# A change to a kernel

A Trainium2 kernel in raw Bass. Each change is traced through the code before it is run; then its result is given, and at the end why.

## The inputs

From the reference program:

~~~python
D_MODEL = 2048
BATCH = 1
SEQ = 256
DEPTH = 2
MIX_WIDTH = D_MODEL
HEAD_DIM = 128
ATTN_WIDTH = MIX_WIDTH // 2
N_HEADS = ATTN_WIDTH // HEAD_DIM
POOL_WIDTH = MIX_WIDTH - ATTN_WIDTH
POOL_WINDOWS = (2, 4, 8, 16)
N_POOL_GROUPS = len(POOL_WINDOWS)
POOL_GROUP = POOL_WIDTH // N_POOL_GROUPS
IN_WIDTH = 3 * ATTN_WIDTH + POOL_WIDTH
DILATED_CONFIGS = ((128, 1), (512, 4), (2048, 16))
Q_BLOCK = 64
ROPE_DIM = HEAD_DIM // 4
ROPE_THETA = 500000.0
D_FF = 4 * D_MODEL
EPS = 1e-6
NEG_BIG = -1e30
kernel_name = "hybrid_dilated_attn_multiscale_pool_encoder"
_drawn_inputs = setup_inputs
def setup_inputs(seed: int = 0) -> dict:
    key = jax.random.key(seed)
    ks = jax.random.split(key, 16)
    f32 = jnp.float32
    def gain(k, n):
        return 1.0 + 0.05 * jax.random.normal(k, (DEPTH, n), f32)
    x = jax.random.normal(ks[0], (BATCH, SEQ, D_MODEL), f32)
    positions = jnp.broadcast_to(jnp.arange(SEQ, dtype=jnp.int32), (BATCH, SEQ))
    return {
        "x": x,
        "positions": positions,
        "g_mix_pre": gain(ks[1], D_MODEL),
        "w_in": jax.random.normal(ks[2], (DEPTH, D_MODEL, IN_WIDTH), f32) * D_MODEL ** -0.5,
        "g_attn_out": gain(ks[3], ATTN_WIDTH),
        "w_pool": jax.random.normal(ks[4], (DEPTH, N_POOL_GROUPS, POOL_GROUP, POOL_GROUP), f32) * POOL_GROUP ** -0.5,
        "pool_scale": 1.0 + 0.1 * jax.random.normal(ks[5], (DEPTH, POOL_WIDTH), f32),
        "g_pool_out": gain(ks[6], POOL_WIDTH),
        "w_out": jax.random.normal(ks[7], (DEPTH, MIX_WIDTH, D_MODEL), f32) * MIX_WIDTH ** -0.5,
        "g_mix_post": gain(ks[8], D_MODEL),
        "g_ffn_pre": gain(ks[9], D_MODEL),
        "w_up": jax.random.normal(ks[10], (DEPTH, D_MODEL, D_FF), f32) * D_MODEL ** -0.5,
        "w_down": jax.random.normal(ks[11], (DEPTH, D_FF, D_MODEL), f32) * D_FF ** -0.5,
        "g_ffn_post": gain(ks[12], D_MODEL),
    }
def setup_inputs(seed=0):
    import zlib
    import numpy as np
    out = dict(_drawn_inputs(seed))
    spreads = {}
    factors = {}
    for name, (base, spread) in spreads.items():
        noise = np.random.default_rng([zlib.crc32(name.encode()), seed]).standard_normal(out[name].shape)
        drawn = base * np.exp(spread * noise) if base else spread * noise
        out[name] = __import__('jax').numpy.asarray(drawn.astype(out[name].dtype))
    for name, factor in factors.items():
        out[name] = (out[name] * factor).astype(out[name].dtype)
    return out
~~~

## The kernel

This version passes the check below. Parts that the changes do not touch are left out, as marked.

~~~python
import numpy as np
import concourse.bass as bass
from concourse import mybir
F32 = mybir.dt.float32
F32R = mybir.dt.float32r
I32 = mybir.dt.int32
ALU = mybir.AluOpType
ACT = mybir.ActivationFunctionType
AX = mybir.AxisListType
P = 128
D = 2048
SEQ = 256
DEPTH = 2
T = SEQ // P
HALF_W = D // 2
HEADS = HALF_W // 128
WINDOWS = (2, 4, 8, 16)
GROUP = HALF_W // len(WINDOWS)
D_FF = 4 * D
ROPE = 32
# ... lines 21 to 23 left out
CH = 512
KT = D // P
PAIRS = 4
FF_GROUPS = D_FF // D
UNITS_A = 8
CHUNKS = D // CH
# ... lines 30 to 45 left out
SQ_H2 = 12
SQ_F = 20
SQ_LAYER = 28
# ... lines 49 to 61 left out
EDGE = max(WINDOWS) // 2
RING = 2 * PAIRS
# ... lines 64 to 69 left out
SEVEN_AT = (0, PAIRS, RING, RING + PAIRS)
# ... lines 71 to 73 left out
def seven_no(l, g, j, n):
    return ((l * WIDE_LAYER) + g * 2 + j) * len(SEVEN_AT) + n
# ... lines 76 to 82 left out
def build(nc, x_in, positions, g_mix_pre, w_in, g_attn_out, w_pool, pool_scale, g_pool_out,
          w_out, g_mix_post, g_ffn_pre, w_up, w_down, g_ffn_post, out):
    top = [((nc.sbuf_base + 31) // 32) * 32]
    def region(nbytes):
        at = top[0]
        top[0] += (nbytes + 31) // 32 * 32
        assert top[0] <= nc.sbuf_usable_end, top[0]
        return at
    def at(name, shape, dtype, offset):
        return nc.alloc_sbuf_tensor_at(name, shape, dtype, offset=offset)
    def own(name, shape, dtype=F32):
        return at(name, shape, dtype, region(4 * int(np.prod(shape[1:]))))
    r_x = region(4 * T * D)
    x = at("x", [P, T, D], F32, r_x)
    kept_sums = at("kept_sums", [P, T, SHARED, CH], F32, r_x)
    x_kept = nc.dram_tensor("x_kept", (DEPTH, T, P, D), F32, kind="Internal").ap()
    raw = own("raw", [P, RAW, 2 * CH])
    w_hi = own("w_hi", [P, RING, 2 * CH], F32R)
    w_lo = own("w_lo", [P, RING, 2 * CH], F32R)
    r_h = region(2 * 4 * KT * SEQ)
# ... lines 103 to 110 left out
    r_f = region(2 * 4 * KT * SEQ)
    f_hi = at("f_hi", [P, KT, SEQ], F32R, r_f)
    f_lo = at("f_lo", [P, KT, SEQ], F32R, r_f + 4 * KT * SEQ)
    wp_hi = at("wp_hi", [P, len(WINDOWS) * 2, GROUP], F32R, r_f)
    wp_lo = at("wp_lo", [P, len(WINDOWS) * 2, GROUP], F32R, r_f + 4 * (KT + 8) * SEQ)
# ... lines 116 to 122 left out
    r_acc = region(4 * T * D)
    acc = at("acc", [P, T, D], F32, r_acc)
    pooled_all = at("pooled_all", [P, 2 * len(WINDOWS), SEQ], F32, r_acc)
    pooled_hi = at("pooled_hi", [P, 2 * len(WINDOWS), SEQ], F32R, r_acc)
    tmp_i = at("tmp_i", [P, T, SEQ], I32, r_acc + 4 * D)
    tmp = [at(f"tmp{n}", [P, T, SEQ], F32, r_acc + 4 * D + 2048 * (n + 1)) for n in range(3)]
    r_qkv = region(4 * 6 * T * CH)
    assert r_qkv == r_acc + 4 * T * D
    proj = at("proj", [P, UNITS_A, T, CH], F32, r_acc + 4 * D)
    r_pooled = r_acc + 4 * D + 4 * 6 * T * CH
    pooled = at("pooled", [P, 2 * len(WINDOWS), SEQ], F32, r_pooled)
    pooled_lo = at("pooled_lo", [P, 2 * len(WINDOWS), SEQ], F32R, r_pooled)
    junk = at("junk", [P, CH], F32, r_qkv + 4 * T * CH)
    h_f = at("h_f", [P, T, 4, P], F32, r_qkv + 8 * T * CH)
    act_f = at("act_f", [P, T, CH], F32, r_qkv)
    r_post = region(4 * D)
    post_row = at("post_row", [P, D], F32, r_post)
    w_pool_s = at("w_pool_s", [P, len(WINDOWS) * 2, GROUP], F32, r_post)
    r_xg = region(4 * XG_SLOTS * CH)
# ... lines 142 to 158 stand in the diff
    gains_half = own("gains_half", [P, 3, DEPTH + 1, KT // 2])
    gain = own("gain", [P, G_LAYER])
    cos_t = own("cos_t", [P, T, ROPE // 2])
    sin_t = own("sin_t", [P, T, ROPE // 2])
    pos_i = own("pos_i", [P, T], I32)
    ss_x = own("ss_x", [P, T, CHUNKS])
    ss_post = own("ss_post", [P, T, CHUNKS])
    mean_sq = own("mean_sq", [P, 12])
    rstd = own("rstd", [P, 12])
    neg_max = own("neg_max", [P, HEADS, T])
    den = own("den", [P, HEADS, T])
    rden = own("rden", [P, HEADS, T])
    minus_half = own("minus_half", [P, 2])
    minus_one = own("minus_one", [P, 1])
    ones = own("ones", [P, 1])
    warm = own("warm", [P, 1])
    rt = [own(f"rt{n}", [P, T, ROPE // 2]) for n in range(6)]
    rt_i = own("rt_i", [P, T, ROPE // 2], I32)
    pos_f = own("pos_f", [P, T])
    freq = own("freq", [P, ROPE // 2])
# ... lines 179 to 181 left out
    t_bank = [nc.alloc_psum_tensor(f"t_bank{n}", [P, CH], F32) for n in range(2)]
    o_bank = nc.alloc_psum_tensor("o_bank", [P, CH], F32)
    ssa_bank = nc.alloc_psum_tensor("ssa_bank", [P, CH], F32)
    sem = nc.alloc_semaphore
# ... lines 186 to 203 left out
    sq_done, mean_ready, rstd_ready = sem("sq_done"), sem("mean_ready"), sem("rstd_ready")
    x_squared = sem("x_squared")
    post_ready, last_ready = sem("post_ready"), sem("last_ready")
    third_done = sem("third_done")
    s_step, s_hi_made, s_lo_made = sem("s_step"), sem("s_hi_made"), sem("s_lo_made")
# ... lines 209 to 214 stand in the diff
                                                         sem("gains_ready"), sem("gain_ready"))
    ident_made, table_step, count_ready, bias_ready = (sem("ident_made"), sem("table_step"),
                                                      sem("count_ready"), sem("bias_ready"))
# ... lines 218 to 252 left out
    with nc.Block() as block:
        @block.sync
        def _(sp):
# ... lines 256 to 284 left out
            def load_group(l, g, last=False):
# ... lines 286 to 292 left out
                low = g * D + HALF_W
# ... lines 294 to 348 left out
            for t in range(T):
                for c in range(CHUNKS):
                    sp.wait_ge(x_ready, 16 * DEPTH + t * CHUNKS + c + 1)
# ... lines 352 to 354 left out
        def _(pe):
            def pair(t, p, hu, half, hi, lo, k0, bank, first, last, result):
                slot = half * PAIRS + p
                begin, end = first and p == 0, last and p == PAIRS - 1
# ... lines 359 to 374 left out
            def unit(hu, result, hi, lo, before=None, tokens_first=False):
                for n in range(4):
                    t, half = (n // 2, n % 2) if tokens_first else (n % 2, n // 2)
# ... lines 378 to 382 left out
            def turned_unit(hu, result, before=None):
                for n in range(4):
                    b, half = n % 2, n // 2
                    if half == 0:
                        pe.wait_ge(acc_free[b], result + 1)
                    for p in range(PAIRS):
# ... lines 389 to 391 left out
                        if b == 0:
                            pe.wait_ge(lo_made, (hu + half) * PAIRS + p + 1 + RAW)
# ... lines 394 to 457 left out
            def first_pair(t, s):
                half, p = s // PAIRS, s % PAIRS
# ... lines 460 to 486 left out
            for l in range(DEPTH):
# ... lines 488 to 564 left out
                def mix_values(c):
# ... lines 566 to 571 left out
                    for e in range(2):
                        h = 2 * c + e
                        pe.wait_ge(tb_free[e], l * 8 + 2 * c + 2)
                        for kt in range(T):
                            mm = pe.matmul(o_bank[:, e * SEQ:(e + 1) * SEQ],
# ... lines 577 to 633 left out
                def turn_f(t):
                    pe.wait_ge(f_ready, l * 32 + t + 1)
                    for j in range(4):
                        tr = pe.transpose(t_bank[t][:, h_cols(j)], act_f[:, t, h_cols(j)],
                                          ident[:, :])
                    tr.then_inc(tb_done[t], 1)
                def three(bank, xh, xl, wh, wl, start, stop):
                    pe.matmul(bank, xh, in_turn(wh), start=start, stop=False)
                    pe.matmul(bank, xh, in_turn(wl), start=False, stop=False)
                    return pe.matmul(bank, xl, in_turn(wh), start=False, stop=stop)
                def bank_free(t, c, j, result):
                    pe.wait_ge(acc_free[t], result + (c if j else 1))
                def seven(g, j, n, hu, result):
                    i = SEVEN_AT[n]
                    no, s0, s1 = seven_no(l, g, j, n), i % RING, i % RING + 1
                    k0, k1 = K_ORDER[i], K_ORDER[i + 1]
                    first, end = n == 0, n == len(SEVEN_AT) - 1
# ... lines 651 to 656 stand in the diff
                    if first and not (isinstance(g, int) and l + g + j == 0):
                        pe.wait_ge(shared_free, shared_done(l, g, j))
                    pe.wait_ge(lo_made, (hu + i // PAIRS) * PAIRS + 2 + RAW)
                    three(ssa_bank[:, :], sh[:, 2, :], sl[:, 2, :], w_hi[:, s0, right],
# ... lines 661 to 667 stand in the diff
                    if first:
# ... lines 669 to 683 stand in the diff
                        if i in SEVEN_AT:
                            seven(g, j, SEVEN_AT.index(i), hu, result)
                        if i - i % 2 in SEVEN_AT:
                            continue
                        pe.wait_ge(lo_made, (hu + i // PAIRS) * PAIRS + i % PAIRS + 1 + RAW)
                        if j == 0:
                            pe.wait_ge(flo_made, l * 32 + g * 8 + kt // 2 + 1)
                        for t in range(T):
                            for c in range(2):
# ... lines 693 to 695 left out
                                mm = three(acc_pair[t][:, c, :], f_hi[:, kt, h_cols(t)],
# ... lines 697 to 700 left out
                                elif i == SLOTS - 1 and t == 0:
                                    mm.then_inc(acc_done, 1)
                                elif i == SLOTS - 1:
                                    mm.then_inc(third_done, 1)
                def group(g, first, last):
                    hu = hu0 + HU_F + g * HU_GROUP
                    r = a0 + ACC_F + g * (2 * CHUNKS)
                    if first:
# ... lines 709 to 718 left out
                    with pe.Fori(2 if first else 0, CHUNKS) as u:
                        turned_unit(hu + u * 2, r + u)
                    def down_last(n, p):
                        if (n, p) in ((2, 3), (3, 2), (3, 3)) and l < DEPTH - 1:
# ... lines 723 to 735 left out
        def _(act):
            def split_hi(hu, half, which=range(PAIRS)):
                for p in which:
                    act.wait_ge(raw_loaded[p], hu * 16 + 16)
                    act.wait_ge(w_used, hu * PAIRS + p + 1)
                    act.copy(w_hi[:, half * PAIRS + p, :], raw[:, p, :]).then_inc(hi_made, 1)
            def side_hi(n, hu, which=range(PAIRS)):
                for p in which:
# ... lines 744 to 746 left out
                    act.copy(w_hi[:, PAIRS + p, :], raw_side[:, p, :]).then_inc(hi_made, 1)
            def h_hi_pair(bank, g, dst):
                for n in range(2):
                    for j in (2 * n, 2 * n + 1):
                        hi = act.mul(dst[:, j, :], bank[:, h_cols(j)],
                                     gain[:, g + j:g + j + 1])
                    hi.then_inc(h_hi_made, 1)
            def stationary_hi(i, dst, slot, k):
                act.wait_ge(xg_ready, i + 1)
                act.copy(dst, xg[:, slot, :].rearrange("p (k n) -> p k n", k=k)).then_inc(st_hi, 1)
            def h_chunks(l, h, which):
                for i in which:
                    t, c = i // CHUNKS, i % CHUNKS
                    act.wait_ge(tb_done[i % 2], l * TB_LAYER + (0, TB_H2)[h] + i // 2 + 1)
                    h_hi_pair(t_bank[i % 2], (G_MIX, G_FFN)[h] + 4 * c,
                              h_hi[:, 4 * c:4 * c + 4, h_cols(t)])
            def h_squares(l, h, t, which=range(CHUNKS)):
                for c in which:
# ... lines 765 to 769 left out
                    if h or i:
                        act.wait_ge(sq_done, l * SQ_LAYER + (0, SQ_H2)[h] + i)
                    act.activation(junk[:, :], x[:, t, c_cols(c)], ACT.Square,
                                   accum_out=ss_x[:, t, c:c + 1]).then_inc(sq_done, 1)
# ... lines 774 to 799 left out
            def h_first(t):
                act.wait_ge(h_f_ready, t + 1)
                act.copy(h_hi[:, 0:4, h_cols(t)], h_f[:, t, :, :]).then_inc(h_hi_made, 2)
# ... lines 803 to 808 left out
            act.copy(warm[:, :], ones[:, :]).then_inc(warm_done, 1)
# ... lines 810 to 833 left out
            for l in range(DEPTH):
# ... lines 835 to 849 left out
                act.copy(rstd_row[:, :], o_bank[:, 0:SEQ]).then_inc(row_ready, 1)
# ... lines 851 to 874 left out
                def y_parts(g):
# ... lines 876 to 884 left out
                    for m in range(2):
                        col = G_POOL + 2 * g + m
                        hi = act.mul(f_hi[:, 8 + 2 * g + m, :],
                                     s_bank[g % 2][:, m * SEQ:(m + 1) * SEQ], gain[:, col:col + 1])
                    hi.then_inc(y_hi_made, 1)
# ... lines 890 to 897 left out
                def take_qk(c):
                    for e in range(2):
                        act.wait_ge(tb_done[e], l * TB_LAYER + TB_QK + 2 * c + 1)
                        act.copy(qk_hi[:, e, :], t_bank[e][:, :]).then_inc(qk_hi_made, 1)
                def exponentials(c):
                    for e in range(2):
                        h = 2 * c + e
                        act.wait_ge(max_ready, l * HEADS + h + 1)
                        for t in range(T):
                            ex = act.activation(probs[:, e, t, :], probs[:, e, t, :], ACT.Exp,
                                                bias=neg_max[:, h, t:t + 1],
# ... lines 909 to 916 left out
                def take_probs_t(c):
                    for e in range(2):
                        act.wait_ge(tb_done[e], l * TB_LAYER + TB_QK + 2 * c + 2)
                        act.copy(probs_t[:, e, :, :],
                                 t_bank[e][:, :].rearrange("p (k n) -> p k n", k=2)
# ... lines 922 to 927 left out
                for c in range(CHUNKS):
# ... lines 929 to 933 left out
                    act.activation(o_sq[:, :], o_bank[:, :], ACT.Square).then_inc(o_squared, 1)
# ... lines 935 to 946 left out
                def post_square(base, n, result, t, c):
                    act.wait_ge(acc_free[t], 1 + result + 1)
                    act.wait_ge(sq_done, l * SQ_LAYER + base + n)
                    act.activation(junk[:, :], acc[:, t, ld(c * CH, CH)], ACT.Square,
                                   accum_out=ss_post[:, t, ld(c, 1)]).then_inc(sq_done, 1)
# ... lines 952 to 970 left out
                def f_chunk_hi(t):
                    act.wait_ge(tb_done[t], l * TB_LAYER + TB_F + 1)
                    act.copy(f_out(f_hi, 0, t), t_bank[t][:, :].rearrange("p (k n) -> p k n", k=4)
                             ).then_inc(fhi_made, 1)
                def turned_hi(g, u, b):
                    act.wait_ge(f_ready, l * 32 + g * 8 + u * 2 + b + 1)
                    act.copy(f_part(f_hi, u, b),
                             act_f[:, b, :].rearrange("p (k n) -> p k n", k=2)
                             ).then_inc(fhi_made, 1)
                def s_rest(g, n):
# ... lines 981 to 992 stand in the diff
                    elif u == 2:
                        split_hi(hu + 2, 0, (0, 1))
# ... lines 995 to 999 left out
                    if (u, 0) in SEVEN_UNIT:
                        split_hi(hu + 3, 1, (0, 1, 2))
                        s_rest(g, SEVEN_UNIT.index((u, 0)))
# ... lines 1003 to 1012 stand in the diff
                        h_first_unit(l, 1, hu)
                        split_hi(hu + 2, 0)
                        f_chunk_hi(0)
                        split_hi(hu + 3, 1, (0, 1, 2))
                        activate(l, 1)
                        split_hi(hu + 3, 1, (3,))
                        f_chunk_hi(1)
# ... lines 1020 to 1025 stand in the diff
                            turned_unit(g, u, hu + u * 2)
                    else:
                        for u in range(CHUNKS):
# ... lines 1029 to 1032 left out
                    seven_hi(g, 0, 2, hu + 10, 0)
                    seven_hi(g, 0, 3, hu + 11, 1)
                    if not last:
                        for n in range(PAIR_HALVES):
                            seven_hi(g, 1, n, hu + 12 + n, n % 2)
                        split_hi(hu + 16, 0)
                        split_hi(hu + 17, 1)
                        return
                    split_hi(hu + 12, 0)
# ... lines 1042 to 1047 stand in the diff
                    act.wait_ge(q_step, 16 * (l + 1))
                    act.dma_start(x[:, 1, :], x_kept[l, 1]).then_inc(x_back[1], 16)
                    r = a0 + ACC_F + g * 8 + CHUNKS
# ... lines 1051 to 1058 left out
                    if l < DEPTH - 1:
# ... lines 1060 to 1066 left out
                    if l < DEPTH - 1:
                        split_hi(hu + HU_GROUP + 1, 1, (0,))
                        h_chunks(l + 1, 0, (3,))
                    act.wait_ge(sq_done, (l + 1) * SQ_LAYER)
# ... lines 1071 to 1075 left out
        def _(dve):
            def split_lo(hu, half, which=range(PAIRS), src=raw):
                for p in which:
                    dve.wait_ge(hi_made, hu * PAIRS + p + 1)
                    slot = half * PAIRS + p
                    dve.tensor_tensor(w_lo[:, slot, :], src[:, p, :],
                                      w_hi[:, slot, :].bitcast(F32), ALU.subtract
                                      ).then_inc(lo_made, 1)
# ... lines 1084 to 1093 left out
            def add_posts(l, h, which):
                for i in which:
# ... lines 1096 to 1105 left out
                    elif (l, i) == (DEPTH, 2 * CHUNKS - 1):
# ... lines 1107 to 1119 left out
            def h_chunks(l, h, which):
                for i in which:
                    t, c = i // CHUNKS, i % CHUNKS
                    g = (G_MIX, G_FFN)[h] + 4 * c
                    for n in range(2):
                        dve.wait_ge(h_hi_made, h_pair(l, h, i) + 2)
                        for j in (2 * n, 2 * n + 1):
                            lo = dve.scalar_tensor_tensor(
# ... lines 1128 to 1143 left out
            def mean_x(l, h, t):
                if h or t == 0:
                    dve.wait_ge(sq_done, l * SQ_LAYER + (0, SQ_H2)[h] + 4 + 4 * t)
# ... lines 1147 to 1167 left out
            dve.memset(gains_d[:, :, DEPTH, :], 0.0).then_inc(setup_done, 1)
            dve.memset(gains_half[:, :, DEPTH, :], 0.0).then_inc(setup_done, 1)
# ... lines 1170 to 1186 left out
            def h_chunk(t, c):
                for n in range(2):
                    dve.wait_ge(h_hi_made, 2 * (2 * c + t) + 2)
                    for j in (2 * n, 2 * n + 1):
                        g = G_MIX + 4 * c + j
                        lo = dve.scalar_tensor_tensor(
# ... lines 1193 to 1226 left out
            def other_gains():
                dve.wait_ge(gains_turned, 2)
                half = KT // 2
# ... lines 1230 to 1235 left out
                def half_rows(n):
                    return ssa_bank[:, (2 + n) * KT:(3 + n) * KT].rearrange("p (l k) -> p l k", l=DEPTH)
                for n in (0, 2):
                    dve.tensor_copy(gains_half[:, n, 0:DEPTH, :], half_rows(n)).then_inc(gains_ready, 1)
                dve.wait_ge(gains_ready, 4)
                dve.tensor_tensor(gains_half[:, 1, 0:DEPTH, :], half_rows(1),
                                  gains_half[:, 2, 0:DEPTH, :], ALU.mult).then_inc(gains_ready, 1)
# ... lines 1243 to 1247 left out
            for l in range(DEPTH):
# ... lines 1249 to 1270 left out
                def turned_u(pos, b):
                    g = 2 * (pos - 1) + b
                    result_stands(dve, b, a0 + pos, hu0 + 2 * pos + 1)
# ... lines 1274 to 1278 left out
                def pool_rows(g):
# ... lines 1280 to 1285 left out
                    lo, hi, now = 0, wide_row, u
                    for n in range(g + 1):
                        near, far = ((1, 0), (1, 1), (2, 2), (4, 4))[n]
                        lo, hi = lo + near, hi - far
                        nxt = u_sum[n % 2]
                        u_do(dve.tensor_tensor(nxt[:, :, lo:hi], now[:, :, lo - near:hi - near],
                                               now[:, :, lo + far:hi + far], ALU.add))
                        now = nxt
                    part = pooled_all[:, 2 * g:2 * g + 2, :]
                    u_do(dve.tensor_tensor(part, now[:, :, EDGE:EDGE + SEQ],
                                           over_count[:, g, None, :].to_broadcast([P, 2, SEQ]),
                                           ALU.mult))
                    dve.tensor_tensor(
                        pooled[:, 2 * g:2 * g + 2, :].rearrange("p k (a n) -> p k n a", a=2),
                        part.rearrange("p k (n a) -> p k n a", a=2),
                        inner.rearrange("p k (n a) -> p k n a", a=2), ALU.subtract
                        ).then_inc(pooled_made, 1)
                def pooled_rest(g):
                    dve.wait_ge(pooled_hi_made, l * 4 + g + 1)
                    dve.tensor_tensor(pooled_lo[:, 2 * g:2 * g + 2, :], pooled[:, 2 * g:2 * g + 2, :],
                                      pooled_hi[:, 2 * g:2 * g + 2, :].bitcast(F32), ALU.subtract
                                      ).then_inc(pooled_ready, 1)
                def pool_weights_lo(g):
                    dve.wait_ge(wp_hi_made, l * 4 + g + 1)
                    dve.tensor_tensor(wp_lo[:, 2 * g:2 * g + 2, :], w_pool_s[:, 2 * g:2 * g + 2, :],
                                      wp_hi[:, 2 * g:2 * g + 2, :].bitcast(F32), ALU.subtract
                                      ).then_inc(pooled_ready, 1)
                u_do(dve.memset(u_t[:, :, 0:EDGE], 0.0))
                u_do(dve.memset(u_t[:, :, EDGE + SEQ:], 0.0))
                for pos in range(1, 6):
# ... lines 1316 to 1321 stand in the diff
                        pooled_rest(pos - 2)
                        pool_weights_lo(pos - 2)
                    if pos > 2:
                        split_lo(hu0 + pos * 2 + 3, 1)
                    else:
                        turned_u(pos, 0)
                        split_lo(hu0 + pos * 2 + 3, 1, (0, 1, 2))
                        turned_u(pos, 1)
                        split_lo(hu0 + pos * 2 + 3, 1, (3,))
# ... lines 1331 to 1333 left out
                for t in range(T):
# ... lines 1335 to 1342 left out
                    for n, (a, b) in enumerate(((x1, cs), (x2, sn), (x2, cs), (x1, sn))):
                        dve.tensor_tensor(rope_tmp[:, n], a, b, ALU.mult).then_inc(rope_step, 1)
                    dve.wait_ge(rope_step, step + 4)
                    dve.tensor_tensor(x1, rope_tmp[:, 0], rope_tmp[:, 1], ALU.subtract
# ... lines 1347 to 1350 left out
                def y_rest(g):
                    dve.wait_ge(y_hi_made, l * 4 + g + 1)
                    for m in range(2):
                        col = G_POOL + 2 * g + m
                        lo = dve.scalar_tensor_tensor(
                            f_lo[:, 8 + 2 * g + m, :], s_bank[g % 2][:, m * SEQ:(m + 1) * SEQ],
                            gain[:, col:col + 1], f_hi[:, 8 + 2 * g + m, :].bitcast(F32),
                            ALU.mult, ALU.subtract)
# ... lines 1359 to 1374 left out
                def qk_rest(c):
                    for e in range(2):
                        dve.wait_ge(qk_hi_made, l * HEADS + 2 * c + e + 1)
                        dve.tensor_tensor(qk_lo[:, e, :], t_bank[e][:, :],
                                          qk_hi[:, e, :].bitcast(F32), ALU.subtract
                                          ).then_inc(tb_free[e], 1)
                def masked_scores(c):
                    for e in range(2):
# ... lines 1383 to 1386 left out
                        dve.scalar_tensor_tensor(
                            probs[:, e].rearrange("p t n -> p (t n)"), s_bank[e][:, :],
                            float(P) ** -0.5, bias[:, :, :].rearrange("p t n -> p (t n)"),
# ... lines 1390 to 1405 left out
                dve.wait_ge(bias_ready, 1)
# ... lines 1407 to 1435 left out
                def mean_post(base, n, col, t):
                    dve.wait_ge(sq_done, l * SQ_LAYER + base + n + 1)
# ... lines 1438 to 1463 left out
                def f_chunk_lo(t):
                    dve.wait_ge(fhi_made, l * 32 + t + 1)
                    dve.tensor_tensor(f_out(f_lo, 0, t),
                                      t_bank[t][:, :].rearrange("p (k n) -> p k n", k=4),
                                      f_out(f_hi, 0, t).bitcast(F32), ALU.subtract
                                      ).then_inc(flo_made, 1)
# ... lines 1470 to 1480 left out
                def turned_lo(g, u, b):
                    dve.wait_ge(fhi_made, l * 32 + g * 8 + u * 2 + b + 1)
                    dve.tensor_tensor(f_part(f_lo, u, b),
                                      act_f[:, b, :].rearrange("p (k n) -> p k n", k=2),
                                      f_part(f_hi, u, b).bitcast(F32), ALU.subtract
                                      ).then_inc(flo_made, 1)
                def down_sum(g, c, t, first, bank):
                    dst = halves(acc[:, t, ld(c * CH, CH)])
                    over_mean = rstd[:, COL_X2 + t:COL_X2 + t + 1]
                    if first:
# ... lines 1491 to 1499 left out
                def wide_sums(g, j, first):
                    result = a0 + ACC_F + g * 8 + CHUNKS + 2 * j
                    hu = hu0 + HU_F + g * HU_GROUP + 2 * CHUNKS + PAIR_HALVES * j
                    for t in range(T):
                        for c in range(2):
                            if t == 0:
                                dve.wait_ge(acc_done, result + c + 1)
                            elif c == 0:
# ... lines 1508 to 1510 left out
                            down_sum(g, 2 * j + c, t, first, acc_pair[t][:, c, :])
                def s_sums(g, n):
                    no = 4 * ((l * FF_GROUPS + g) * len(SEVEN_AT) + n)
# ... lines 1514 to 1517 left out
                    dve.tensor_tensor(out[:, 2, :], z[:, 0, h_cols(0)], z[:, 0, h_cols(1)],
                                      ALU.subtract).then_inc(s_step, 1)
                    dve.wait_ge(s_step, no + 2)
                    dve.tensor_tensor(out[:, 1, :], out[:, 0, :], z[:, 0, h_cols(0)], ALU.subtract
                                      ).then_inc(s_step, 1)
                    dve.wait_ge(s_step, no + 3)
                    dve.tensor_tensor(out[:, 3, :], z[:, 1, h_cols(0)], out[:, 1, :], ALU.subtract
                                      ).then_inc(s_step, 1)
                def s_rest(g, n):
                    dve.wait_ge(s_hi_made, (l * FF_GROUPS + g) * len(SEVEN_AT) + n + 1)
# ... lines 1528 to 1561 stand in the diff
                        dve.wait_ge(x_saved, 16 * T * (l + 1))
                    dve.wait_ge(t_used, 3 * seven_no(l, g, j, len(SEVEN_AT)) - 1)
                    for k, bank in enumerate((ssa_bank, t_bank[0], t_bank[1], o_bank)):
                        dst = kept_sums[:, 1 - j, k, :]
                        if first:
                            dve.tensor_copy(dst, bank[:, :]).then_inc(shared_free, 1)
                        else:
                            dve.tensor_tensor(dst, bank[:, :], dst, ALU.add
                                              ).then_inc(shared_free, 1)
                def combine(j, which):
# ... lines 1572 to 1585 left out
                    elif which == 1:
# ... lines 1587 to 1589 left out
                    elif which == 2:
# ... lines 1591 to 1598 left out
                def wide_pair(g, j, first, last=False):
                    hu = hu0 + HU_F + g * HU_GROUP + 2 * CHUNKS + PAIR_HALVES * j
                    seven_lo(g, j, 2, hu + 2, 0)
# ... lines 1602 to 1610 stand in the diff
                        split_lo(nxt, 0, (2,))
                        wide_sums(g, j, first)
# ... lines 1613 to 1623 stand in the diff
                        if u == CHUNKS - 1:
                            seven_lo(g, 0, 0, hu + u * 2 + 2, 0)
                        else:
# ... lines 1627 to 1629 left out
                        if first and u > 1:
# ... lines 1631 to 1633 left out
                            split_lo(hu + u * 2 + 3, 1, (0,))
                        turned_lo(g, u, 0)
                        if (u, 0) in SEVEN_UNIT:
# ... lines 1637 to 1642 stand in the diff
                        if (u, 0) in SEVEN_UNIT:
                            s_rest(g, SEVEN_UNIT.index((u, 0)))
                        if u < CHUNKS - 1:
                            split_lo(hu + u * 2 + 3, 1, (3,))
                        turned_lo(g, u, 1)
                        if (u, 1) in SEVEN_UNIT:
# ... lines 1649 to 1655 stand in the diff
                        f_chunk_lo(0)
                        split_lo(hu + 3, 1)
                        f_chunk_lo(1)
# ... lines 1659 to 1666 left out
                    if first:
                        dve.wait_ge(rstd_ready, T + l * RS_LAYER + RS_X2 + T)
                    wide_pair(g, 0, first, last)
                    if not last:
                        wide_pair(g, 1, first)
# ... lines 1672 to 1681 left out
                    for c in range(CHUNKS - 1):
                        for t in range(T):
                            dve.wait_ge(sq_done, l * SQ_LAYER + SQ_F + ff_order(t, c) + 1)
# ... lines 1685 to 1697 left out
                    if l < DEPTH - 1:
# ... lines 1699 to 1702 left out
                    if l == DEPTH - 1:
                        last_gain(l, 0, 1, a0 + ACC_F + g * 8 + CHUNKS + c)
                    if l < DEPTH - 1:
                        h_chunks(l + 1, 0, (2,))
                    mean_post(SQ_F, ff_order(1, c), COL_POST2, 1)
                    if l < DEPTH - 1:
# ... lines 1709 to 1713 left out
            add_posts(DEPTH, 0, range(4, 8))
        @block.gpsimd
        def _(pool):
            def stationary_lo(i, hi, lo, slot, k):
                pool.wait_ge(st_hi, i + 1)
                pool.tensor_tensor(lo, xg[:, slot, :].rearrange("p (k n) -> p k n", k=k),
                                   hi.bitcast(F32), ALU.subtract).then_inc(st_lo, 1)
# ... lines 1721 to 1728 left out
            def post_gain(l, h, t, c):
                pool.wait_ge(sq_done, l * SQ_LAYER + (SQ_F, SQ_B2)[h]
# ... lines 1731 to 1753 left out
            def rope_tables():
                ang, theta_c, r, turns, p1, p2 = (a[:, :, :] for a in rt)
                q = rt_i[:, :, :]
                half = ROPE // 2
# ... lines 1758 to 1802 left out
            def bias_table():
# ... lines 1804 to 1824 left out
                pool.sem_inc(bias_ready, 1)
            def count_rows():
# ... lines 1827 to 1834 left out
                pool.sem_inc(count_ready, 1)
# ... lines 1836 to 1864 left out
def kernel(**inputs):
# ... lines 1866 to 1869 left out
    for name in _INS:
        a = np.ascontiguousarray(inputs[name])
        arrays[f"in_{name}"] = a
        args.append(nc.dram_tensor(f"in_{name}", a.shape, mybir.dt.from_np(a.dtype),
                                   kind="ExternalInput").ap())
# ... lines 1875 to 1878 left out
~~~

## The check

Each version is built for the chip and then run in the instruction-level simulator with its race detector on. The run must end, and the outputs must be finite and agree with the reference within bounds. A version can fail by a data race, a semaphore race, a deadlock, NaN or inf, wrong values, a read of memory that it has not written, or a refusal by the build. The simulator fills memory that was never written with NaN and refuses most reads of bytes that still belong to an earlier tile.

## Change 1, to the kernel above

~~~diff
--- before.py
+++ after.py
@@ -142,17 +142,21 @@
     xg = at("xg", [P, XG_SLOTS, CH], F32, r_xg)
     rope_tmp = at("rope_tmp", [P, 4, 4, 4, ROPE // 2], F32, r_xg)
     raw_side = at("raw_side", [P, RAW, 2 * CH], F32, r_h + 16384)
-    t_hi = at("t_hi", [P, 3, CH], F32R, r_qkv + 12 * CH)
-    t_sum = at("t_sum", [P, 3, CH], F32, r_qkv + 24 * CH)
-    t_lo = at("t_lo", [P, 3, CH], F32R, r_qkv + 24 * CH)
+    r_tables = region(4 * (T * SEQ + len(WINDOWS) * SEQ))
+    bias = at("bias", [P, T, SEQ], F32, r_tables)
+    over_count = at("over_count", [P, len(WINDOWS), SEQ], F32, r_tables + 4 * T * SEQ)
+    bias_kept = nc.dram_tensor("bias_kept", (P, T, SEQ), F32, kind="Internal").ap()
+    over_kept = nc.dram_tensor("over_kept", (P, len(WINDOWS), SEQ), F32, kind="Internal").ap()
+    r_t = ((r_qkv + 12 * CH, r_qkv + 24 * CH), (r_qkv, r_tables))
+    t_hi = [at(f"t_hi{n}", [P, 3, CH], F32R, hi) for n, (hi, _) in enumerate(r_t)]
+    t_sum = [at(f"t_sum{n}", [P, 3, CH], F32, low) for n, (_, low) in enumerate(r_t)]
+    t_lo = [at(f"t_lo{n}", [P, 3, CH], F32R, low) for n, (_, low) in enumerate(r_t)]
     r_s = ((r_qkv + 36 * CH, r_qkv + 40 * CH), (r_qkv + 44 * CH, r_xg), (r_xg + 4 * CH, r_post),
            (r_post + 4 * CH, r_post + 8 * CH))
     s_hi = [at(f"s_hi{n}", [P, 4, P], F32R, hi) for n, (hi, _) in enumerate(r_s)]
     s_sum = [at(f"s_sum{n}", [P, 4, P], F32, low) for n, (_, low) in enumerate(r_s)]
     s_lo = [at(f"s_lo{n}", [P, 4, P], F32R, low) for n, (_, low) in enumerate(r_s)]
     ident = own("ident", [P, P])
-    bias = own("bias", [P, T, SEQ])
-    over_count = own("over_count", [P, len(WINDOWS), SEQ])
     rows_mix = at("rows_mix", [2 * KT, P], F32, r_f)
     rows_others = at("rows_others", [5 * KT, P], F32, r_f + 4 * P)
     gains_d = own("gains_d", [P, 2, DEPTH + 1, KT])
@@ -209,6 +213,7 @@
     t_step, t_third = sem("t_step"), sem("t_third")
     t_hi_made, t_lo_made, t_used = sem("t_hi_made"), sem("t_lo_made"), sem("t_used")
     shared_free, q_step = sem("shared_free"), sem("q_step")
+    tables_saved, tables_back = sem("tables_saved"), sem("tables_back")
     x_saved, x_back = sem("x_saved"), [sem(f"x_back{t}") for t in range(T)]
     f_ready, fhi_made, flo_made = sem("f_ready"), sem("fhi_made"), sem("flo_made")
     setup_done, gains_turned, gains_ready, gain_ready = (sem("setup_done"), sem("gains_turned"),
@@ -651,6 +656,7 @@
                     left, right = c_cols(0), c_cols(1)
                     early, late = h_cols(0), h_cols(1)
                     sh, sl = s_hi[n], s_lo[n]
+                    th, tl = t_hi[n % 2], t_lo[n % 2]
                     if j == 0:
                         pe.wait_ge(flo_made, l * 32 + g * 8 + k1 // 2 + 1)
                         pe.wait_ge(s_lo_made, (l * FF_GROUPS + g) * len(SEVEN_AT) + n + 1)
@@ -661,7 +667,14 @@
                           w_lo[:, s0, right], first, end)
                     three(t_bank[0][:, :], f_hi[:, k0, early], f_lo[:, k0, early], w_hi[:, s0, left],
                           w_lo[:, s0, left], first, end).then_inc(w_used, 1)
+                    def shared_products():
+                        pe.wait_ge(t_lo_made, no + 1)
+                        three(t_bank[1][:, :], sh[:, 0, :], sl[:, 0, :], th[:, 0, :], tl[:, 0, :],
+                              first, end).then_inc(t_used, 1)
+                        three(o_bank[:, :], sh[:, 1, :], sl[:, 1, :], th[:, 1, :], tl[:, 1, :],
+                              first, end).then_inc(t_used, 1)
                     if first:
+                        shared_products()
                         bank_free(0, 0, j, result)
                     three(acc_pair[0][:, 0, :], f_hi[:, k1, early], f_lo[:, k1, early],
                           w_hi[:, s1, left], w_lo[:, s1, left], first, False)
@@ -669,15 +682,12 @@
                         bank_free(0, 1, j, result)
                     three(acc_pair[0][:, 1, :], sh[:, 3, :], sl[:, 3, :], w_hi[:, s1, right],
                           w_lo[:, s1, right], first, False).then_inc(w_used, 1)
-                    pe.wait_ge(t_lo_made, no + 1)
-                    three(t_bank[1][:, :], sh[:, 0, :], sl[:, 0, :], t_hi[:, 0, :], t_lo[:, 0, :],
-                          first, end).then_inc(t_used, 1)
-                    three(o_bank[:, :], sh[:, 1, :], sl[:, 1, :], t_hi[:, 1, :], t_lo[:, 1, :],
-                          first, end).then_inc(t_used, 1)
                     if first:
                         bank_free(1, 0, j, result)
+                    else:
+                        shared_products()
                     three(acc_pair[1][:, 0, :], f_hi[:, k1, late], f_lo[:, k1, late],
-                          t_hi[:, 2, :], t_lo[:, 2, :], first, False).then_inc(t_used, 1)
+                          th[:, 2, :], tl[:, 2, :], first, False).then_inc(t_used, 1)
                 def down_wide(g, j, hu, result):
                     for i in range(SLOTS):
                         slot, kt = i % RING, K_ORDER[i]
@@ -981,12 +991,16 @@
                     act.wait_ge(s_step, 4 * ((l * FF_GROUPS + g) * len(SEVEN_AT) + n) + 4)
                     act.copy(s_hi[n][:, :, :], s_sum[n][:, :, :]).then_inc(s_hi_made, 1)
                 def seven_hi(g, j, n, hu, half):
+                    act.wait_ge(t_third, seven_no(l, g, j, n) + 1)
+                    split_hi(hu, half, (0, 1))
+                    sums_hi(g, j, n)
+                    split_hi(hu, half, (2, 3))
+                def sums_hi(g, j, n):
                     no = seven_no(l, g, j, n)
-                    act.wait_ge(t_third, no + 1)
-                    split_hi(hu, half, (0, 1))
+                    if (j, n) == (0, 1):
+                        act.wait_ge(flo_made, l * 32 + g * 8 + 8)
                     act.wait_ge(t_step, 3 * no + 3)
-                    act.copy(t_hi[:, :, :], t_sum[:, :, :]).then_inc(t_hi_made, 1)
-                    split_hi(hu, half, (2, 3))
+                    act.copy(t_hi[n % 2][:, :, :], t_sum[n % 2][:, :, :]).then_inc(t_hi_made, 1)
                 def turned_unit(g, u, hu):
                     if u == CHUNKS - 1:
                         seven_hi(g, 0, 0, hu + 2, 0)
@@ -1003,10 +1017,16 @@
                         split_hi(hu + 3, 1, (3,))
                     elif u < CHUNKS - 1:
                         split_hi(hu + 3, 1)
+                    elif u == CHUNKS - 1:
+                        act.wait_ge(t_third, seven_no(l, g, 0, 1) + 1)
+                        split_hi(hu + 3, 1, (0, 1))
                     turned_hi(g, u, 1)
                     if u == CHUNKS - 1:
                         s_rest(g, 3)
-                        seven_hi(g, 0, 1, hu + 3, 1)
+                        if isinstance(g, int) and g == 0:
+                            act.wait_ge(sq_done, l * SQ_LAYER + SQ_H2 + 8)
+                        sums_hi(g, 0, 1)
+                        split_hi(hu + 3, 1, (2, 3))
                 def group(g, first, last):
                     hu = hu0 + HU_F + g * HU_GROUP
                     if first:
@@ -1020,6 +1040,12 @@
                         act.wait_ge(x_ready, l * 16 + 16)
                         for t in range(T):
                             act.dma_start(x_kept[l, t], x[:, t, :]).then_inc(x_saved, 16)
+                        if l == 0:
+                            act.wait_ge(count_ready, 1)
+                            act.wait_ge(bias_ready, 1)
+                            act.dma_start(bias_kept, bias[:, :, :]).then_inc(tables_saved, 16)
+                            act.dma_start(over_kept, over_count[:, :, :]
+                                          ).then_inc(tables_saved, 16)
                         for u in range(1, CHUNKS):
                             if u > 1:
                                 h_squares(l, 1, u - 2)
@@ -1042,6 +1068,9 @@
                     act.wait_ge(t_used, 3 * seven_no(l, g, 0, len(SEVEN_AT)))
                     act.dma_start(post_row[:, :], g_ffn_post[ld(l, 1), :].to_broadcast([P, D])
                                   ).then_inc(post_row_loaded, 16)
+                    if l < DEPTH - 1:
+                        act.dma_start(bias[:, :, :], bias_kept).then_inc(tables_back, 16)
+                        act.dma_start(over_count[:, :, :], over_kept).then_inc(tables_back, 16)
                     side_hi(2 * l, hu + 13)
                     split_hi(hu + HU_GROUP - 2, 0)
                     side_hi(2 * l + 1, hu + HU_GROUP - 1)
@@ -1316,6 +1345,8 @@
                     if pos >= 2:
                         if (l, pos) == (0, 2):
                             dve.wait_ge(count_ready, 1)
+                        elif pos == 2:
+                            dve.wait_ge(tables_back, 32 * l)
                         pool_rows(pos - 2)
                     split_lo(hu0 + pos * 2 + 2, 0)
                     if pos >= 2:
@@ -1528,34 +1559,40 @@
                     dve.tensor_tensor(s_lo[n][:, :, :], s_sum[n][:, :, :],
                                       s_hi[n][:, :, :].bitcast(F32), ALU.subtract
                                       ).then_inc(s_lo_made, 1)
-                def seven_lo(g, j, n, hu, half, between=None):
+                def weight_sums(g, j, n, hu):
                     no = seven_no(l, g, j, n)
                     top_l, top_r = raw[:, 0, c_cols(0)], raw[:, 0, c_cols(1)]
                     low_l, low_r = raw[:, 1, c_cols(0)], raw[:, 1, c_cols(1)]
-                    again = not (isinstance(g, int) and l + g + j + n == 0)
+                    out = t_sum[n % 2]
+                    again = not (isinstance(g, int) and l + g + j == 0 and n < 2)
                     if again:
-                        dve.wait_ge(t_used, 3 * no - 2)
+                        dve.wait_ge(t_used, 3 * no - 5)
+                    elif n == 1:
+                        dve.wait_ge(tables_saved, 32)
                     dve.wait_ge(raw_loaded[0], hu * 16 + 16)
-                    dve.tensor_tensor(t_sum[:, 0, :], top_r, top_l, ALU.subtract
+                    dve.tensor_tensor(out[:, 0, :], top_r, top_l, ALU.subtract
                                       ).then_inc(t_step, 1)
                     dve.wait_ge(raw_loaded[1], hu * 16 + 16)
                     dve.tensor_tensor(top_r, low_r, top_r, ALU.subtract).then_inc(t_third, 1)
                     dve.wait_ge(t_step, 3 * no + 1)
                     if again:
-                        dve.wait_ge(t_used, 3 * no - 1)
-                    dve.tensor_tensor(t_sum[:, 1, :], low_r, t_sum[:, 0, :], ALU.subtract
+                        dve.wait_ge(t_used, 3 * no - 4)
+                    dve.tensor_tensor(out[:, 1, :], low_r, out[:, 0, :], ALU.subtract
                                       ).then_inc(t_step, 1)
                     dve.wait_ge(t_step, 3 * no + 2)
                     if again:
-                        dve.wait_ge(t_used, 3 * no)
-                    dve.tensor_tensor(t_sum[:, 2, :], low_l, t_sum[:, 1, :], ALU.subtract
+                        dve.wait_ge(t_used, 3 * no - 3)
+                    dve.tensor_tensor(out[:, 2, :], low_l, out[:, 1, :], ALU.subtract
                                       ).then_inc(t_step, 1)
+                def sums_lo(g, j, n):
+                    dve.wait_ge(t_hi_made, seven_no(l, g, j, n) + 1)
+                    dve.tensor_tensor(t_lo[n % 2][:, :, :], t_sum[n % 2][:, :, :],
+                                      t_hi[n % 2][:, :, :].bitcast(F32), ALU.subtract
+                                      ).then_inc(t_lo_made, 1)
+                def seven_lo(g, j, n, hu, half):
+                    weight_sums(g, j, n, hu)
                     split_lo(hu, half, (0, 1))
-                    dve.wait_ge(t_hi_made, no + 1)
-                    dve.tensor_tensor(t_lo[:, :, :], t_sum[:, :, :], t_hi[:, :, :].bitcast(F32),
-                                      ALU.subtract).then_inc(t_lo_made, 1)
-                    if between is not None:
-                        between()
+                    sums_lo(g, j, n)
                     split_lo(hu, half, (2, 3))
                 def shared_sums(g, j, first):
                     if first and j == 0:
@@ -1602,9 +1639,16 @@
                     seven_lo(g, j, 3, hu + 3, 1)
                     nxt = hu + PAIR_HALVES
                     if j == 0 and not last:
-                        seven_lo(g, 1, 0, nxt, 0, between=lambda: shared_sums(g, j, first))
+                        weight_sums(g, 1, 0, nxt)
+                        split_lo(nxt, 0, (0, 1))
+                        sums_lo(g, 1, 0)
+                        shared_sums(g, j, first)
+                        split_lo(nxt, 0, (2, 3))
+                        weight_sums(g, 1, 1, nxt + 1)
                         wide_sums(g, j, first)
-                        seven_lo(g, 1, 1, nxt + 1, 1)
+                        split_lo(nxt + 1, 1, (0, 1))
+                        sums_lo(g, 1, 1)
+                        split_lo(nxt + 1, 1, (2, 3))
                     elif j == 0:
                         split_lo(nxt, 0, (0, 1))
                         shared_sums(g, j, first)
@@ -1613,11 +1657,11 @@
                         split_lo(nxt, 0, (3,))
                         split_lo(nxt + 1, 1, src=raw_side)
                     else:
-                        split_lo(nxt, 0)
+                        split_lo(nxt, 0, (0, 1))
                         shared_sums(g, j, first)
-                        split_lo(nxt + 1, 1, (0, 1))
+                        split_lo(nxt, 0, (2, 3))
                         wide_sums(g, j, first)
-                        split_lo(nxt + 1, 1, (2, 3))
+                        split_lo(nxt + 1, 1)
                 def group(g, first, last):
                     hu = hu0 + HU_F + g * HU_GROUP
                     def turned_unit(u):
@@ -1637,6 +1681,9 @@
                             s_sums(g, SEVEN_UNIT.index((u, 0)))
                         if u < CHUNKS - 1:
                             split_lo(hu + u * 2 + 3, 1, (1,))
+                        if u == CHUNKS - 1:
+                            weight_sums(g, 0, 1, hu + u * 2 + 3)
+                            split_lo(hu + u * 2 + 3, 1, (0, 1))
                         turned_square(g, u, 1)
                         if u < CHUNKS - 1:
                             split_lo(hu + u * 2 + 3, 1, (2,))
@@ -1649,7 +1696,8 @@
                             s_sums(g, SEVEN_UNIT.index((u, 1)))
                         if u == CHUNKS - 1:
                             s_rest(g, 3)
-                            seven_lo(g, 0, 1, hu + u * 2 + 3, 1)
+                            sums_lo(g, 0, 1)
+                            split_lo(hu + u * 2 + 3, 1, (2, 3))
                     if first:
                         h_first_unit(l, 1, hu)
                         split_lo(hu + 2, 0)
~~~

### Trace

1. The diff, hunk by hunk.
- Allocation: `bias` and `over_count` move into one region `r_tables`; DRAM copies `bias_kept`, `over_kept`; `t_hi/t_sum/t_lo` become two slots, slot 1 at `r_qkv` (hi) and `r_tables` (sum, lo).
- New semaphores `tables_saved`, `tables_back`.
- PE `seven`: `th, tl` chosen by `n % 2`; `shared_products()` runs early when `first`.
- ACT: `seven_hi` split, new `sums_hi` with a `flo_made` wait; seven (0,1) is spread around `turned_hi(g, u, 1)`, with a new `sq_done` wait.
- ACT: save DMAs at `l == 0`, restore DMAs in the last group.
- DVE: `tables_back` wait; `seven_lo` split into `weight_sums` and `sums_lo`, `t_used` thresholds lowered by 3; reorderings in `wide_pair` and `turned_unit`.

2. Bytes. `r_tables` is 4·(512 + 1024) = 6144 B, the same as the two removed `own` calls, and `t_sum[1]` is 3·512·4 = 6144 B, so it covers both tables exactly. `t_hi[1]` covers `r_qkv` + 0 to 6144. `act_f` is `r_qkv` + 0 to 4096 and `junk` is `r_qkv` + 4096 to 6144. `t_hi[0]` starts at 12·512 = 6144, so the two hi slots do not overlap. The new aliases are `t_hi[1]` over `act_f` and `junk`, and `t_sum[1]` over the tables.

3. `t_used` counts. Each seven makes three increments in the order 0, 1, 2 on both branches, so seven m gives 3m+1 to 3m+3. Slot `n % 2` was last used by seven no−2, since four sevens per (g, j) keep parity. Its increments are 3no−5, 3no−4, 3no−3, which are the new thresholds: no = 2 waits for 1, 2, 3; no = 5 waits for 10, 11, 12. Sevens 0 and 1 skip through `n < 2`. ACT's write of `t_hi` follows `t_step >= 3*no+3`, which follows the wait for 3no−3, so PE has finished with that slot.

4. The tables. The saves wait for `count_ready` and `bias_ready`. DVE waits `tables_saved >= 32` before its first `t_sum[1]` write at no = 1. The Trainium skill, "DMA: Bandwidth & Descriptors", warns that two DMAs on one semaphore can fill each other's count; 32 is the total of both, so it means both landed. `tables_back` is waited at 32·1 = 32, also the total, at `pos == 2` of layer 1, ahead of `pool_rows` and of the later `masked_scores`. The restore follows `act.wait_ge(t_used, 3 * seven_no(l, g, 0, len(SEVEN_AT)))`, the count after seven (g, 0, 3), which is the last reader of `t_lo[1]`: the last group calls only `wide_pair(g, 0, first, last)`. In layer 1, DVE's reads of `bias` are earlier on its own queue, and DVE waits for their `score_ready` before the first `t_sum[1]` write.

5. `t_hi[1]` against `act_f` and `junk`, first write of a group. `sums_hi(g, 0, 1)` waits `flo_made >= l*32 + g*8 + 8`, the increment of `turned_lo(g, 3, 1)`, the last DVE reader of `act_f`; that instruction itself waited for `turned_hi(g, 3, 1)` through `fhi_made`. DVE issues `turned_lo(g, u, 1)` before `sums_lo(g, 0, 1)`, so this wait is reachable. For `junk`, g = 0 waits `sq_done >= l*28 + 12 + 8`, the eighth `h_squares` write. This direction is covered.

6. The other direction: who writes `act_f` in group g+1 while PE may still read `t_hi[1]` in seven (g, 1, 3)? The writer is `turned_square`, whose body is left out. It squares a result PE produces in group g+1, and `tb`/result waits of that kind follow matmuls issued after seven (g, 1, 3); the Trainium skill, "TensorE: Matmul & The Clock Gate", states matmuls complete in program order. DVE also reads `t_hi[1]` in `sums_lo(g, 1, 3)`, whose `t_lo_made` PE waits for. For `post_square` writing `junk` in the last group, `act.wait_ge(t_used, ...)` of step 4 comes first on ACT. The printed lines give no open path here.

7. Deadlock at the end of `turned_unit`, u = 3, hu' = hu+9. DVE order: `seven_lo(g,0,0)`, `turned_lo(3,0)`, `weight_sums(g,0,1)`, `split_lo(hu',1,(0,1))`, `turned_square(3,1)`, `turned_lo(3,1)`, `s_rest(g,3)`, `sums_lo`, `split_lo(hu',1,(2,3))`. ACT order: `t_third` wait, `split_hi(hu',1,(0,1))`, `turned_hi(3,1)`, `s_rest`, `sums_hi`, `split_hi(2,3)`. `split_hi` needs `w_used >= hu'*4 + p + 1`, the release of ring slots 4 and 5 from half unit hu+7. PE's `turned_unit` runs n = 0..3 as (b, half) = (0,0), (1,0), (0,1), (1,1), so those slots are released during n = 3. Pass n = 3 needs neither `turned_square(3,1)` nor new `lo_made` (that wait is under `b == 0`). The release arrives, and the chain moves on. `weight_sums` needs `t_used >= 3no−3`, from the previous group.

8. Does the earlier `weight_sums` clobber raw? It reads `raw[:,0]`, `raw[:,1]` after `raw_loaded >= hu*16+16` and overwrites `top_r`; ACT's moved `split_hi` keeps its `t_third` wait. The reload of those raw slots is in left-out SP lines. `split_lo(…,(0,1))` still follows the four subtracts on DVE, and the order of `hi_made` and `lo_made` increments, p = 0..3 per half unit, is unchanged.

9. `wide_pair`, j = 0, not last. `sums_lo(g,1,0)` then `shared_sums` equals the old `between` position. `weight_sums(g,1,1,nxt+1)` now precedes `wide_sums`. It needs raw 0 and 1 loaded for nxt+1, which follows `split_lo(nxt,0,(0,1))`, already issued, and `t_used >= 3no−3`, from seven (g,0,3), whose last product PE issues with no further wait after the one that `shared_sums` waits for. PE in seven (g,1,0) waits `shared_free`, then `t_lo_made >= no+1`, both given before `wide_sums`, and only then `bank_free`. `wide_sums` needs `acc_done` and `third_done` from j = 0, which need `lo_made` only up to hu+3. No cycle forms.

10. `wide_pair`, j = 1. `shared_sums` now precedes `split_lo(nxt,0,(2,3))`; it needs seven (g,1,3), whose inputs DVE gave earlier. `wide_sums` precedes `split_lo(nxt+1,1)` and depends on the end of `down_wide` only. `shared_sums` keeps `t_used >= 3*seven_no(...,4) − 1`, the `o_bank` product of n = 3, which in the non-first branch still follows the `ssa_bank` and `t_bank[0]` products.

11. PSUM and operands. The early `shared_products()` writes `t_bank[1]` and `o_bank` after the `shared_free` wait; for the first seven of a layer, `flo_made` at k1 follows `f_chunk_lo(1)` or not according to `K_ORDER`, which is left out, but `t_lo_made >= no+1` comes from DVE after it. Each group keeps its own bank and `start=first`. New DMAs are fp32 to fp32 from ACT, `[128, 512]` and `[128, 1024]` elements; `no` arithmetic with a register `g` has the form used before.

12. Weighing. No printed line leaves a conflict or a cycle. The riskiest new access is ACT's copy into `t_hi[1]` over `act_f` and `junk`, closed by `act.wait_ge(flo_made, l * 32 + g * 8 + 8)` and the `sq_done` wait. The remaining risk is a race through the left-out `turned_square`. The forecast is that the version passes.

Verdict before the run: it passes the check (chance of passing: 77 in 100).

### Result

The version passed the check. It also gave the right result on a Trainium2 chip.

## Why change 1 passed

A near version read memory that it had not written, or went out of bounds:

~~~text
RuntimeError: Attempt to read data for sbuf tensor tables_91 (id: 48) accessed memory that's potentially conflicting with
  - bias_89 (line 92, 
~~~

From that version to this one:

~~~diff
--- before.py
+++ after.py
@@ -146,6 +146,6 @@
     bias = at("bias", [P, T, SEQ], F32, r_tables)
     over_count = at("over_count", [P, len(WINDOWS), SEQ], F32, r_tables + 4 * T * SEQ)
-    tables = at("tables", [P, 3 * CH], F32, r_tables)
-    tables_kept = nc.dram_tensor("tables_kept", (P, 3 * CH), F32, kind="Internal").ap()
+    bias_kept = nc.dram_tensor("bias_kept", (P, T, SEQ), F32, kind="Internal").ap()
+    over_kept = nc.dram_tensor("over_kept", (P, len(WINDOWS), SEQ), F32, kind="Internal").ap()
     r_t = ((r_qkv + 12 * CH, r_qkv + 24 * CH), (r_qkv, r_tables))
     t_hi = [at(f"t_hi{n}", [P, 3, CH], F32R, hi) for n, (hi, _) in enumerate(r_t)]
@@ -1044,5 +1044,7 @@
                             act.wait_ge(count_ready, 1)
                             act.wait_ge(bias_ready, 1)
-                            act.dma_start(tables_kept[:, :], tables[:, :]).then_inc(tables_saved, 16)
+                            act.dma_start(bias_kept, bias[:, :, :]).then_inc(tables_saved, 16)
+                            act.dma_start(over_kept, over_count[:, :, :]
+                                          ).then_inc(tables_saved, 16)
                         for u in range(1, CHUNKS):
                             if u > 1:
@@ -1068,5 +1070,6 @@
                                   ).then_inc(post_row_loaded, 16)
                     if l < DEPTH - 1:
-                        act.dma_start(tables[:, :], tables_kept[:, :]).then_inc(tables_back, 16)
+                        act.dma_start(bias[:, :, :], bias_kept).then_inc(tables_back, 16)
+                        act.dma_start(over_count[:, :, :], over_kept).then_inc(tables_back, 16)
                     side_hi(2 * l, hu + 13)
                     split_hi(hu + HU_GROUP - 2, 0)
@@ -1344,5 +1347,5 @@
                             dve.wait_ge(count_ready, 1)
                         elif pos == 2:
-                            dve.wait_ge(tables_back, 16 * l)
+                            dve.wait_ge(tables_back, 32 * l)
                         pool_rows(pos - 2)
                     split_lo(hu0 + pos * 2 + 2, 0)
@@ -1566,5 +1569,5 @@
                         dve.wait_ge(t_used, 3 * no - 5)
                     elif n == 1:
-                        dve.wait_ge(tables_saved, 16)
+                        dve.wait_ge(tables_saved, 32)
                     dve.wait_ge(raw_loaded[0], hu * 16 + 16)
                     dve.tensor_tensor(out[:, 0, :], top_r, top_l, ALU.subtract
~~~

The delicate place is `r_tables`, 4·(512 + 1024) = 6144 bytes. `bias` and `over_count` now share it with `t_sum[1]` and `t_lo[1]` (3·512·4 = 6144 bytes), so both tables must go to DRAM and come back.

The deciding rule is the simulator's, and the message shows it: bytes belong to the tensor name that last wrote them, and most reads under another name are refused, the save DMA's here among them. The near version declared `tables = at("tables", [P, 3 * CH], F32, r_tables)` and saved it with `act.dma_start(tables_kept[:, :], tables[:, :])`. No printed line writes `tables` before that save, and the bytes still belonged to `bias`. The message names this pair, `tables_91` against `bias_89`. The instruction is not named, but the diff removes the declaration of `tables` together with its uses, and the save DMA is the only one of them that reads it.

This version saves each table under its own name: `act.dma_start(bias_kept, bias[:, :, :])` and `act.dma_start(over_kept, over_count[:, :, :]`. It restores under the same names with `act.dma_start(bias[:, :, :], bias_kept)` and `act.dma_start(over_count[:, :, :], over_kept)`. Layer 1's `masked_scores` and `pool_rows` therefore read bytes last written as `bias` and `over_count`. The near version addresses the same bytes, so it would likely be harmless on a chip (not run).

The trace in hindsight. Step 4 came nearest: it checked the ordering of the saves and restores and the totals of 32, but the near version had the same ordering, with totals of 16 for its single DMAs, and still failed. It never checked the names under which the bytes are read, and step 12 ranked `t_hi[1]` as the riskiest access instead.

Step 2 is false in "The new aliases are `t_hi[1]` over `act_f` and `junk`". `proj` spans `r_acc` + 8192 to 40960 and `r_qkv` is `r_acc` + 16384, so `t_hi[1]` also overlies `proj`.

Steps 6, 7, 8 and 11 rested on left-out lines: `turned_square`, the `w_used` releases, the SP reloads and `K_ORDER`. The run settles those doubts: no race was reported, nothing deadlocked, and the chip's result was right.

To carry over. When a change overlays a new buffer on live tables and spills them to DRAM, check that every save and every later read uses the tensor name that last wrote those bytes, and that the restore writes under the name the later readers use.
